# A change to a kernel

A Trainium2 kernel in raw Bass. Each change is traced through the code before it is run; then its result is given, and at the end why.

## The inputs

From the reference program:

~~~python
D_MODEL = 1024
BATCH = 1
SEQ = 256
DEPTH = 2
N_MIXERS = 2
N_POOL_GROUPS = 4
POOL_GROUP = D_MODEL // N_POOL_GROUPS
POOL_WINDOWS = (2, 4, 8, 16)
N_HEADS = 16
QK_NOPE = 64
QK_ROPE = 32
V_HEAD = 64
Q_LORA = D_MODEL // 4
KV_LORA = D_MODEL // 8
ROPE_THETA = 10000.0
D_FF = 11 * D_MODEL // 4
Q_BLOCK = 128
EPS = 1e-6
N_MOD = 9
N_POOL_LAYERS = (DEPTH + 1) // 2
N_MLA_LAYERS = DEPTH // 2
ATTN_SCALE = (QK_NOPE + QK_ROPE) ** -0.5
DEPTH_2 = 1
CONV_DIM = 512
CONV_WIDTH = 3
NSA_HEADS = 8
NSA_KV_GROUPS = 2
NSA_HPG = NSA_HEADS // NSA_KV_GROUPS
NSA_HEAD_DIM = 64
NSA_DIM = NSA_HEADS * NSA_HEAD_DIM
CMP_LEN = 32
CMP_STRIDE = 16
CMP_HIDDEN = 256
SLC_LEN = 64
SLC_TOPN = 8
SLC_FORCE_BONUS = 1e6
WINDOW = 512
NSA_QBLOCK = 64
GDN_HEADS = 4
GDN_HEAD_DIM = 128
GDN_DIM = GDN_HEADS * GDN_HEAD_DIM
GDN_CONV = 4
GDN_CHUNK = 64
N_BRANCH = 3
BRANCH_DIM = 512
D_IN = 3 * CONV_DIM + NSA_DIM + 6 * NSA_KV_GROUPS * NSA_HEAD_DIM + 3 * NSA_HEADS + 4 * GDN_DIM + 2 * GDN_HEADS
def setup_inputs(seed=0):
    out = dict(first_inputs(seed))
    for name, value in second_inputs(seed + 1).items():
        if name != "x":
            out[name + "_2"] = value
    return out
def setup_inputs(seed=0):
    import zlib
    import numpy as np
    out = dict(_drawn_inputs(seed))
    spreads = {}
    factors = {'pool_b': 3.349,
     'mla_q_norm': 4.126,
     'norm_mix_2': 5.455,
     'nsa_qk_gain_2': 57.127,
     'cmp_pe_2': 64.0,
     'gdn_a_log_2': 3.159,
     'gdn_out_gain_2': 64.0,
     'b_gate_2': 24.499,
     'norm_ffn_2': 19.041,
     'b_router_group_2': 26.766,
     'b_router_expert_2': 57.524,
     'cmp_w1_2': 3.42,
     'cmp_w2_2': 3.11}
    for name, (base, spread) in spreads.items():
        noise = np.random.default_rng([zlib.crc32(name.encode()), seed]).standard_normal(out[name].shape)
        drawn = base * np.exp(spread * noise) if base else spread * noise
        out[name] = __import__('jax').numpy.asarray(drawn.astype(out[name].dtype))
    for name, factor in factors.items():
        out[name] = (out[name] * factor).astype(out[name].dtype)
    return out
~~~

## The kernel

This version passes the check below. Parts that the changes do not touch are left out, as marked.

~~~python
from contextlib import ExitStack
import concourse.bass as bass
from concourse import mybir
F32 = mybir.dt.float32
ALU = mybir.AluOpType
ACT = mybir.ActivationFunctionType
AX = mybir.AxisListType
P = 128
S = 256
D = 1024
KT = D // P
TT = S // P
SLOT = KT * P
CHUNK = 3 * SLOT
RING = 6
EPS = 1e-6
DEPTH = 2
NF = 2816 // P
HEADS = 16
MLA_SCALE = (64 + 32) ** -0.5
NSA_T = 4
NCMP = 15
GH = 4
NU = GH * TT
E = 32
# ... lines 26 to 35 stand in the diff
    _at += _c
NCHUNK = _at
COLS = {}
NCOL = 0
for _n, _c in [("c", 8), ("ada_b", 144), ("norm_g", 96), ("pool_b", 8), ("pool_scale", 8),
               ("norm_mix", 8), ("norm_ffn", 8), ("b_gate", 24), ("q_norm", 2), ("kv_norm", 1),
               ("conv_a", 12), ("conv_g", 48), ("qk_gain", 4), ("out_gain", 1), ("pe", 32),
# ... lines 43 to 47 left out
def build(nc, stream, cols_d, ident_d, x_d, out_d):
    ctx = ExitStack()
    with ctx:
# ... lines 51 to 53 left out
        def sem(name):
            if name not in names:
                names[name] = ctx.enter_context(nc.semaphore(name))
            return names[name]
        ring = sb("ring", [P, RING, CHUNK])
        X = sb("X", [P, KT, S])
        H = sb("H", [P, KT, S])
        mem = sb("mem", [P, 26, 1024])
# ... lines 62 to 64 left out
        mod = sb("mod", [P, DEPTH, 72])
        modA = sb("modA", [P, DEPTH, 3, KT])
        modC = sb("modC", [P, DEPTH, 3, KT])
        silc = sb("silc", [P, KT])
# ... lines 69 to 75 left out
        psS = ctx.enter_context(nc.psum_tensor("psS", [P, 2, 512], F32))
        ident, ones, before = cst[:, 0:P], cst[:, P:2 * P], cst[:, 2 * P:3 * P]
        iota = cst[:, 3 * P:3 * P + CAP]
        def blk(i, n=1):
            return mem[:, i:i + n, :].rearrange("p a b -> p (a b)")
        def tiles(i, n=1, w=S):
            return blk(i, n).rearrange("p (t s) -> p t s", s=w)
        def col(name, i, n=1):
            a = COLS[name][0] + i
            return cols[:, a:a + n]
# ... lines 86 to 91 stand in the diff
            if isinstance(i, int):
                eng.wait_ge(full[(n + i) % RING], 16 * ((n + i) // RING + 1))
            else:
                eng.wait_ge(full[n % RING], i * 16 // RING + 16 * (n // RING + 1))
        class Chain:
            def __init__(self, eng, name):
                self.eng, self.name, self.n = eng, name, {}
            def link(self, ins, name=None):
                name = name or self.name
                self.n[name] = self.n.get(name, 0) + 1
                ins.then_inc(sem(name), 1)
                self.eng.wait_ge(sem(name), self.n[name])
        def pre_cols(n):
            if n < 6:
                i, s = divmod(n, 3)
                return (lambda k: modA[:, i, s, k:k + 1]), (lambda k: mod[:, i, 24 * s + k:24 * s + k + 1])
            name = "norm_mix" if n == 6 else "norm_ffn"
            return (lambda k: col(name, k)), None
        block = ctx.enter_context(nc.Block())
        @block.sync
        def _(sp):
            sp.dma_start(cols[:, :], cols_d).then_inc(sem("cols_in"), 16)
            sp.dma_start(cst[:, :], ident_d).then_inc(sem("cst_in"), 16)
            for j in range(RING):
                sp.dma_start(ring[:, j, :], stream[j, :, :]).then_inc(full[j], 16)
                if j == 2:
                    sp.dma_start(X[:, :, :], x_d).then_inc(sem("x_in"), 16)
            whole = NCHUNK // RING * RING
            with sp.Fori(1, NCHUNK // RING) as r:
                i = r * RING
                for j in range(RING):
                    sp.wait_ge(chunk_used, i + (j + 1 - RING))
                    sp.dma_start(ring[:, j, :], stream[bass.ds(i + j, 1), :, :].rearrange("o p n -> (o p) n")).then_inc(full[j], 16)
            for n in range(whole, NCHUNK):
                sp.wait_ge(chunk_used, n + 1 - RING)
                sp.dma_start(ring[:, n % RING, :], stream[n, :, :]).then_inc(full[n % RING], 16)
# ... lines 128 to 130 left out
        LAT, CQN, QN, QR, ROT, KRM = tiles(4), tiles(5), tiles(6, 2), tiles(8), tiles(9), tiles(10)
# ... lines 132 to 176 left out
        msk = BASE["msk"]
        def mask(a, n=P):
            return chunk(msk, a, a + n)
        NSA_UNITS = [(t, y, g) for t in range(NSA_T) for y in range(3) for g in range(2)]
        @block.tensor
        def _(pe):
# ... lines 183 to 200 stand in the diff
                for k in range(KT):
                    last = mm(psS[:, 0, 0:S], ones, SQ[:, k, :], start=(k == 0), stop=(k == KT - 1))
                last.then_inc(sem("pre_sum"), 1)
            def post_norm(n):
                for k in range(KT):
                    if k % 2 == 0:
# ... lines 207 to 216 stand in the diff
                        for k in range(KT):
                            if isinstance(i, int) and f == 0 and u == 0:
                                pe.wait_ge(h_ready, 8 * norm + k + 1)
                            last = mm(psG[:, t % 2, u * S:(u + 1) * S],
# ... lines 221 to 246 stand in the diff
                pe.wait_ge(sem("pooled"), 1)
                for m in range(KT):
                    g, dt = divmod(m, 2)
                    for k in range(2):
                        a = (g * 4 + dt * 2 + k) * P
                        last = mm(psA[:, m // 2, (m % 2) * S:(m % 2 + 1) * S], chunk(c, a, a + P),
                                  SQ[:, 2 * g + k, :], start=(m % 2 == 0 and k == 0),
                                  stop=(k == 1))
                last.then_inc(chunk_used, 1)
# ... lines 256 to 271 left out
            def mla():
                c = BASE["mla"]
                for m in range(4):
                    cc, s = c + m // 3, m % 3
                    arrived(pe, cc)
                    for k in range(KT):
                        if m == 0:
                            pe.wait_ge(h_ready, 8 * 4 + k + 1)
                        last = mm(psA[:, m, 0:S], chunk(cc, s * SLOT + k * P, s * SLOT + k * P + P),
                                  H[:, k, :], start=(k == 0), stop=(k == KT - 1))
                    if m == 2:
                        last.then_inc(chunk_used, 1)
                last.then_inc(sem("mla_lat"), 1)
                pe.wait_ge(sem("mla_sq"), 1)
                for k in range(2):
                    mm(psS[:, 0, 0:S], ones, ROT[:, k, :], start=(k == 0), stop=(k == 1))
                mm(psS[:, 1, 0:S], ones, ROT[:, 2, :], start=True, stop=True).then_inc(sem("mla_sum"), 1)
                pe.wait_ge(sem("mla_cqn"), 1)
                for m in range(12):
# ... lines 291 to 293 left out
                    for k in range(2):
                        j = 2 * m + k
                        cc, a = (c + 1, SLOT + j * P) if j < 16 else (c + 2, (j - 16) * P)
                        if j in (0, 16):
                            arrived(pe, cc)
                        last = mm(psA[:, b, 0:S], chunk(cc, a, a + P), CQN[:, k, :],
                                  start=(k == 0), stop=(k == 1))
                    if m == 7:
                        last.then_inc(chunk_used, 1)
# ... lines 303 to 308 left out
                arrived(pe, c + 3)
                pe.wait_ge(sem("mla_q"), 3)
                rot = chunk(c + 3, 2 * SLOT + 512, 2 * SLOT + 640)
# ... lines 312 to 319 left out
                def prep(h):
                    if h >= 1:
                        pe.wait_ge(sem("mla_ql"), h)
                    a = SLOT + h * P
                    ins = mm(psS[:, 0, 0:S], chunk(c + 2, a, a + P), QN[:, h // 2, :], start=True, stop=True)
                    ins.then_inc(sem("mla_qlps"), 1)
# ... lines 326 to 347 left out
                def up(h):
# ... lines 349 to 353 left out
                    last = mm(psS[:, 1, 0:S], chunk(c + 3, h * P, h * P + P), OL[:, h % 2, :],
                              start=(h % 2 == 0), stop=(h % 2 == 1))
                    last.then_inc(sem("mla_up"), 1)
                attention(HEADS, "mla_", prep, scores, blocks, product, lambda h: up(h - 1))
                up(HEADS - 1)
                pe.wait_ge(sem("mla_up"), HEADS)
                pe.sem_inc(chunk_used, 2)
                pe.wait_ge(sem("mla_o"), HEADS // 2)
                for m in range(KT):
                    cc, s = c + 4 + m // 3, m % 3
                    arrived(pe, cc)
                    for k in range(KT):
                        last = mm(psA[:, m // 2, (m % 2) * S:(m % 2 + 1) * S],
                                  chunk(cc, s * SLOT + k * P, s * SLOT + k * P + P), MO[:, k, :],
                                  start=(m % 2 == 0 and k == 0), stop=(k == KT - 1))
                    if s == 2 or m == KT - 1:
                        last.then_inc(chunk_used, 1)
            def hybrid_in():
                c = BASE["hyb"]
                for m in range(40):
                    cc, s, j = c + m // 3, m % 3, m // 2
                    arrived(pe, cc)
# ... lines 376 to 385 left out
                    elif s == 2:
                        last.then_inc(chunk_used, 1)
                    if m % 2 == 1 and s == 2:
                        pe.wait_ge(sem("u_ps"), j + 1)
                        pe.sem_inc(chunk_used, 1)
# ... lines 391 to 395 left out
                last.then_inc(chunk_used, 1)
            def nsa():
# ... lines 398 to 442 left out
                pe.sem_inc(chunk_used, 3)
# ... lines 444 to 465 left out
                def product(u):
                    t, y, g = NSA_UNITS[u]
                    first, final = (y == 0 and g == 0), (y == 2 and g == 1)
# ... lines 469 to 478 left out
            def gdn():
# ... lines 480 to 556 left out
                last.then_inc(chunk_used, 1)
            def merge():
# ... lines 559 to 561 left out
                for j in range(24):
# ... lines 563 to 575 left out
                    if s == 1:
                        pe.wait_ge(sem("mrg_ps"), j + 1)
                        pe.sem_inc(chunk_used, 1)
                c = BASE["out"]
                for m in range(KT):
# ... lines 581 to 588 left out
                    if s == 2:
                        last.then_inc(chunk_used, 1)
                last.then_inc(sem("hyb_acc"), 1)
            def router():
# ... lines 593 to 599 left out
                last.then_inc(chunk_used, 1)
# ... lines 601 to 608 left out
                mm(psS[:, 0, E:2 * E], ones, ASG[:, 0, :], start=False, stop=True).then_inc(sem("rt_cnt"), 1)
# ... lines 610 to 614 left out
            def sparse():
                c0 = BASE["moe"]
                def gather(r, p):
# ... lines 618 to 622 left out
                    for k in range(KT):
                        for t in range(TT):
                            off = t * E * CAP + p * P
                            src = SEL[:, bass.ds(r * (3 * P) + off, P)] if not isinstance(r, int) else SEL[:, off:off + P]
# ... lines 627 to 629 left out
                def gate_up(r, p, e):
                    if e == 0:
                        pe.wait_ge(sem("sp_xe"), r * 3 + (p + 1))
                    if p:
                        pe.wait_ge(sem("sp_act"), r * 6 + (2 * p - 1 + e))
                    c = c0 + 8 * p
                    for f in range(FE):
                        for u in range(2):
                            slot = 8 * e + 2 * f + u
                            if slot % 3 == 0 or slot == 8:
                                arrived(pe, c + slot // 3, r * 24)
                            for k in range(KT):
                                last = mm(psS[:, e, u * S + f * CAP:u * S + (f + 1) * CAP], piece(c, slot, k),
                                          XE[:, k, e * CAP:(e + 1) * CAP],
                                          start=(f == 0 and u == 0 and k == 0), stop=(k == KT - 1))
                            if slot % 3 == 2:
                                last.then_inc(chunk_used, 1)
                    last.then_inc(sem("sp_gu"), 1)
                def down(r, p):
                    pe.wait_ge(sem("sp_act"), r * 6 + (2 * p + 2))
                    if p < NP - 1 or not isinstance(r, int):
                        pe.wait_ge(sem("sp_xe"), r * 3 + (p + 2))
                    c = c0 + 8 * p
                    for e in range(2):
                        for f in range(FE):
                            slot = 16 + 4 * e + f
                            if slot % 3 == 0:
                                arrived(pe, c + slot // 3, r * 24)
                            for m in range(KT):
                                last = mm(psG[:, m // 4, (m % 4) * P + e * CAP:(m % 4) * P + (e + 1) * CAP],
                                          piece(c, slot, m), HACT[:, e, f * CAP:(f + 1) * CAP],
                                          start=(e == 0 and f == 0 and m % 4 == 0), stop=(f == FE - 1))
                            if slot % 3 == 2:
                                last.then_inc(chunk_used, 1)
# ... lines 664 to 668 left out
                def scatter(r, p, final=False):
                    pe.wait_ge(sem("sp_ys"), r * 3 + (p + 1))
                    for m in range(KT):
                        src = SELGT[:, bass.ds(r * (3 * S) + p * S, S)] if not isinstance(r, int) else \
                            SELGT[:, p * S:(p + 1) * S]
                        last = mm(psA[:, m // 2, (m % 2) * S:(m % 2 + 1) * S], YS[:, m * P:(m + 1) * P], src,
                                  start=(isinstance(r, int) and p == 0 and m % 2 == 0), stop=final)
                    return last
                def step(r, p):
                    gate_up(r, p, 0)
                    if p:
                        turn(r, p - 1)
                    gate_up(r, p, 1)
                    if not isinstance(r, int) or p < NP - 1:
# ... lines 683 to 685 left out
                    down(r, p)
# ... lines 687 to 700 left out
                with pe.Fori(0, 4) as r:
# ... lines 702 to 706 left out
                scatter(0, NP - 1, final=True).then_inc(sem("moe_acc"), 1)
            def dense():
                c0, t0 = BASE["moe"], 4 * NF
# ... lines 710 to 723 left out
                def step(r, p):
                    c, n = c0 + 8 * p, t0 + 8 * p
                    for j in range(8):
                        pe.wait_ge(sem("act_ready"), r * 24 + (n + j - 1))
                        for u in range(2):
                            slot = 2 * j + u
                            if slot % 3 == 0:
                                arrived(pe, c + slot // 3, r * 24)
# ... lines 732 to 734 left out
                            if slot % 3 == 2 and u == 0:
                                last.then_inc(chunk_used, 1)
                        last.then_inc(sem("gu_ready"), 1)
                        if (2 * j + 1) % 3 == 2:
                            pe.wait_ge(sem("gu_ready"), r * 24 + (n + j + 1))
                            pe.sem_inc(chunk_used, 1)
                    for j in range(8):
                        slot = 16 + j
                        if slot % 3 == 0:
                            arrived(pe, c + slot // 3, r * 24)
                        pe.wait_ge(sem("act_ready"), r * 24 + (n + j + 1))
                        for m in range(KT):
                            first = isinstance(r, int) and p == 0 and j == 0 and m % 2 == 0
                            last = mm(psA[:, m // 2, (m % 2) * S:(m % 2 + 1) * S], piece(c, slot, m), HD[:, j, :],
                                      start=first, stop=(j == 7))
                        if slot % 3 == 2:
                            last.then_inc(chunk_used, 1)
                step(0, 0)
                with pe.Fori(0, 5) as r:
                    for j in range(3):
# ... lines 755 to 774 stand in the diff
            post_norm(4)
            pre_norm(5)
            ffn(BASE["ffn3"], 3 * NF, NF, 5)
            post_norm(5)
            pre_norm(6)
            hybrid_in()
# ... lines 781 to 793 left out
        def _(ac):
            A = nc.scalar.activation
            ch = Chain(ac, "act_step")
            def root(dst, ps, scale):
                A(dst, ps, ACT.Sqrt, bias=eps[:, 0:1], scale=scale).then_inc(sem("root_ready"), 1)
# ... lines 799 to 803 left out
            def post_norm(n):
                for b in range(4):
                    ac.wait_ge(sem("y_ready"), 4 * n + b + 1)
                    A(SQ[:, 2 * b:2 * b + 2, :], Y[:, 2 * b:2 * b + 2, :], ACT.Square).then_inc(sem("post_sq"), 1)
                ac.wait_ge(sem("post_sum"), n + 1)
                root(rstd[:, :], psS[:, 0, 0:S], 1.0 / D)
            def ffn(t0, nf):
                def one(i, t):
                    ac.wait_ge(sem("gu_ready"), i + (t + 1))
                    if t >= 2:
                        ac.wait_ge(sem("act_ready"), i + (t - 1))
                    A(sg[:, t % 2, :], psG[:, t % 2, 0:S], ACT.Silu).then_inc(sem("silu_ready"), 1)
                one(0, t0)
                one(0, t0 + 1)
                with ac.Fori(0, nf - 2, 2) as i:
                    one(i, t0 + 2)
                    one(i, t0 + 3)
# ... lines 821 to 838 left out
            def mla():
# ... lines 840 to 848 left out
                for g in range(3):
                    if g < 2:
                        ac.wait_ge(sem("mla_qps"), 1) if g == 0 else ac.wait_ge(chunk_used, BASE["mla"] + 2)
# ... lines 852 to 876 left out
            def hybrid_in():
# ... lines 878 to 888 left out
                ac.wait_ge(chunk_used, BASE["hyb"] + 14)
# ... lines 890 to 915 left out
            def gdn():
                ac.wait_ge(sem("gdn_z"), 1)
                A(AL, col("a_log", 0, 4), ACT.Exp)
                ch.link(A(EGC, GX, ACT.Abs))
                ch.link(A(EGC, EGC, ACT.Exp, scale=-1.0))
                A(EGC, EGC, ACT.Ln, bias=ones[:, 0:1]).then_inc(sem("gdn_ln"), 1)
# ... lines 922 to 947 left out
                ac.wait_ge(chunk_used, msk + 1)
                root(blk(0).rearrange("p (b n) -> p b n", b=2), psA[:, 0:2, :], 1.0 / P)
            def merge():
                for j in range(24):
# ... lines 952 to 955 left out
                    A(sg[:, j % 2, :], psG[:, j % 2, 0:S], ACT.Sigmoid,
                      bias=col("b_gate", 8 * r + m)).then_inc(sem("mrg_sig"), 1)
# ... lines 958 to 963 left out
            def sparse():
# ... lines 965 to 967 left out
                with ac.Fori(0, NP) as p:
# ... lines 969 to 971 left out
                    ac.wait_ge(chunk_used, p * 8 + (BASE["moe"] + 8))
                    A(YT.rearrange("p (b m) s -> p b (m s)", b=2), psG[:, :, :], ACT.Copy).then_inc(sem("sp_yt"), 1)
            def dense():
# ... lines 975 to 977 left out
                ffn(4 * NF, E * FE)
            ac.wait_ge(sem("cols_in"), 16)
            A(silc[:, :], col("c", 0, 8), ACT.Silu).then_inc(sem("silc_ready"), 1)
            pre_norm(0)
            ffn(0, NF)
            post_norm(0)
            pre_norm(1)
            post_norm(1)
            pre_norm(2)
            ffn(NF, NF)
            post_norm(2)
            pre_norm(3)
            ffn(2 * NF, NF)
            post_norm(3)
            pre_norm(4)
            mla()
            post_norm(4)
            pre_norm(5)
            ffn(3 * NF, NF)
            post_norm(5)
# ... lines 998 to 1007 left out
                sparse()
            with ac.Else():
                dense()
            ac.wait_ge(sem("moe_acc"), 1)
        @block.vector
        def _(ve):
# ... lines 1014 to 1027 stand in the diff
                ve.wait_ge(sem("root_ready"), n)
                roots.link(V.reciprocal(dst, dst))
            def pre_norm(n):
                V.tensor_tensor(SQ[:, 4:8, :], X[:, 4:8, :], X[:, 4:8, :], ALU.mult).then_inc(sem("pre_sq_dve"), 1)
                root(rstd[:, :])
                scale, shift = pre_cols(n)
                for b in range(2):
                    link(V.tensor_tensor(H[:, 4 * b:4 * b + 4, :], X[:, 4 * b:4 * b + 4, :],
                                         rstd[:, None, :].to_broadcast([P, 4, S]), ALU.mult))
                    for k in range(4 * b, 4 * b + 4):
                        if shift is None:
                            ins = V.tensor_scalar(H[:, k, :], H[:, k, :], scale(k), None, ALU.mult)
                        else:
                            ins = V.tensor_scalar(H[:, k, :], H[:, k, :], scale(k), shift(k), ALU.mult, ALU.add)
                        ins.then_inc(h_ready, 1)
            def post_norm(n, done, layer, s, from_acc=True):
                if from_acc:
                    ve.wait_ge(chunk_used, done)
                    for b in range(4):
                        V.tensor_copy(Y[:, 2 * b:2 * b + 2, :], psA[:, b, :].rearrange("p (a s) -> p a s", a=2))\
                            .then_inc(sem("y_ready"), 1)
                root(rstd[:, :])
                for k in range(KT):
                    last = V.scalar_tensor_tensor(Y[:, k, :], Y[:, k, :], modC[:, layer, s, k:k + 1], rstd[:, :],
# ... lines 1052 to 1063 stand in the diff
                iot = iota[:, None, :].to_broadcast([P, E, CAP])
                for t in range(TT):
                    sel = SEL[:, t * E * CAP:(t + 1) * E * CAP].rearrange("p (e s) -> p e s", s=CAP)
                    last = V.tensor_tensor(sel, iot, POS[:, t, :, None].to_broadcast([P, E, CAP]), ALU.is_equal)
                link(last, "sp_sel")
                for t in range(TT):
                    sel = SEL[:, t * E * CAP:(t + 1) * E * CAP].rearrange("p (e s) -> p e s", s=CAP)
# ... lines 1071 to 1088 left out
                with ve.Fori(0, NP - 2) as r:
# ... lines 1090 to 1097 left out
            def dense():
# ... lines 1099 to 1101 left out
                with ve.Fori(0, NP) as p:
                    for j in range(8):
                        t = 4 * NF + j
                        ve.wait_ge(sem("silu_ready"), p * 8 + (t + 1))
                        V.tensor_tensor(sg[:, t % 2, :], sg[:, t % 2, :],
                                        GB[:, bass.ds(p * (2 * S) + (j // FE) * S, S)], ALU.mult)\
# ... lines 1108 to 1111 left out
            def pool():
                c = BASE["pool"]
                arrived(ve, c)
# ... lines 1115 to 1120 left out
                link(V.tensor_tensor(pb[:, :, 1:w], pa[:, :, 0:w - 1], pa[:, :, 1:w], ALU.add))
                link(V.tensor_tensor(pa[:, 2:8, 1:w - 1], pb[:, 2:8, 0:w - 2], pb[:, 2:8, 2:w], ALU.add))
                link(V.tensor_tensor(pb[:, 4:8, 2:w - 2], pa[:, 4:8, 0:w - 4], pa[:, 4:8, 4:w], ALU.add))
                link(V.tensor_tensor(pa[:, 6:8, 4:w - 4], pb[:, 6:8, 0:w - 8], pb[:, 6:8, 8:w], ALU.add))
                for g in range(4):
                    src = (pb, pa, pb, pa)[g]
                    inv = chunk(c, 2048 + g * S, 2048 + (g + 1) * S)
# ... lines 1128 to 1131 left out
                ve.wait_ge(chunk_used, c + 1)
                for m in range(KT):
                    last = V.tensor_scalar(Y[:, m, :], psA[:, m // 2, (m % 2) * S:(m % 2 + 1) * S],
                                           col("pool_b", m), col("pool_scale", m), ALU.add, ALU.mult)
                    if m % 2 == 1:
                        last.then_inc(sem("y_ready"), 1)
            def attention(n, p, first, finish):
                for u in range(-1, n):
                    if u + 1 < n:
                        v = u + 1
                        ve.wait_ge(sem(p + "score"), v + 1)
                        first(v)
# ... lines 1144 to 1149 left out
            def mla():
                c = BASE["mla"]
                root(rstd[:, :])
                for k in range(2):
                    V.scalar_tensor_tensor(CQN[:, k, :], LAT[:, k, :], col("q_norm", k), rstd[:, :],
                                           ALU.mult, ALU.mult)
                root(CQN[:, 3, :])
                link(V.scalar_tensor_tensor(CQN[:, 2, :], LAT[:, 2, :], col("kv_norm", 0), CQN[:, 3, :],
                                            ALU.mult, ALU.mult), "mla_cqn")
                ve.wait_ge(sem("mla_rot"), 1)
                arrived(ve, c + 3)
                cos = chunk(c + 3, 2 * SLOT, 2 * SLOT + S)
                sin = chunk(c + 3, 2 * SLOT + S, 2 * SLOT + 2 * S)
# ... lines 1163 to 1165 left out
                link(V.tensor_tensor(QR, QR, ROT, ALU.add))
# ... lines 1167 to 1169 left out
                link(V.tensor_tensor(LAT[:, 3, :], LAT[:, 3, :], ROT[:, 0, :], ALU.add))
# ... lines 1171 to 1174 left out
                def first(u):
# ... lines 1176 to 1187 left out
                attention(HEADS, "mla_", first, finish)
                out(HEADS - 1)
            def small():
# ... lines 1191 to 1204 left out
                for y in range(2):
                    pe_ = col("pe", 16 * y, 16)
                    for g in range(2):
# ... lines 1208 to 1210 left out
                        V.tensor_tensor(BL[y][:, :, g, :], src, pe_[:, :, None].to_broadcast([P, 16, NCMP]),
                                        ALU.add).then_inc(sem("blocks_ready"), 1)
# ... lines 1213 to 1215 left out
            def nsa():
# ... lines 1217 to 1246 left out
                def first(u):
# ... lines 1248 to 1268 left out
            def gdn():
# ... lines 1270 to 1345 left out
                link(V.scalar_tensor_tensor(blk(3), blk(3), col("out_gain", 0), blk(0), ALU.mult, ALU.mult))
                link(V.tensor_tensor(blk(15), blk(3), blk(13), ALU.mult), "yg_ready")
            def merge():
                for j in range(24):
# ... lines 1350 to 1354 left out
                    else:
                        link(V.tensor_tensor(act[:, 0, :], sg[:, j % 2, :], ps, ALU.mult), "mrg_out")
                        link(V.tensor_tensor(Y[:, m, :], Y[:, m, :], act[:, 0, :], ALU.add),
# ... lines 1358 to 1360 left out
            def add_acc():
                for b in range(4):
                    last = V.tensor_tensor(X[:, 2 * b:2 * b + 2, :], X[:, 2 * b:2 * b + 2, :],
                                           psA[:, b, :].rearrange("p (a s) -> p a s", a=2), ALU.add)
                link(last, "x_ready")
            def router():
# ... lines 1367 to 1384 left out
                ve.wait_ge(chunk_used, BASE["out"] + 3)
                rt = psS[:, 1, 0:72].rearrange("p (t c) -> p t c", t=2)
                b36 = col("b_rt", 0, 36)[:, None, :].to_broadcast([P, 2, 36])
                link(V.tensor_tensor(LGT, rt, b36, ALU.add))
# ... lines 1389 to 1396 left out
                for t in range(2):
# ... lines 1398 to 1401 left out
                    link(V.tensor_tensor(LE[:, t, :].rearrange("p (g e) -> p g e", g=4),
                                         LE[:, t, :].rearrange("p (g e) -> p g e", g=4), o4, ALU.add))
# ... lines 1404 to 1406 left out
                link(V.tensor_reduce(Z[:, 2], EXL, AX.X, ALU.add))
                first_max(LE, W32, O1, 3, 32)
                link(V.scalar_tensor_tensor(T1, O1, -2.0, LE, ALU.mult, ALU.add))
                first_max(T1, W32, O2, 4, 32)
                link(V.tensor_tensor(ASG, O1, O2, ALU.add), "rt_asg")
                link(V.tensor_tensor(Z[:, 5], Z[:, 3], Z[:, 4], ALU.add))
# ... lines 1413 to 1417 left out
                link(V.tensor_tensor(O2, O2, Z[:, 4].to_broadcast([P, 2, 32]), ALU.mult))
                link(V.tensor_tensor(G3, O1, O2, ALU.add), "rt_gate")
                ve.wait_ge(sem("rt_cnt"), 1)
                link(V.tensor_tensor(POS, ASG, psS[:, 0, 0:2 * E].rearrange("p (t e) -> p t e", t=2), ALU.mult))
                link(V.tensor_reduce(blk(22)[:, 128:129], blk(22)[:, 64:128], AX.X, ALU.max), "rt_max1")
                link(V.tensor_scalar(POS, POS, -1.0, None, ALU.add))
# ... lines 1424 to 1453 stand in the diff
            nsa()
            gdn()
            merge()
            pre_norm(7)
            router()
            n = ve.value_load(most[0:1, 0:1], min_val=0, max_val=S)
# ... lines 1460 to 1466 left out
        def _(po):
            for lev in range(7):
                if lev == 0:
                    po.wait_ge(sem("gdn_ltout"), 1)
                    po.wait_ge(sem("gdn_l"), 1)
                    arrived(po, msk)
# ... lines 1473 to 1481 left out
def _slots(w):
    import numpy as np
    k, m = w.shape
    w = w.reshape(k // P, P, m // P, P).transpose(2, 1, 0, 3)
    return [np.ascontiguousarray(w[i]).reshape(P, -1) for i in range(m // P)]
def _pack_stream(a):
    import numpy as np
    out = np.zeros((NCHUNK, P, CHUNK), np.float32)
    def put(name, parts, at=0):
        c, w = BASE[name], at
        for p in parts:
            n = p.shape[1]
            while n:
                q, o = divmod(w, CHUNK)
# ... lines 1496 to 1509 stand in the diff
    put("pool", [pw, np.broadcast_to(inv.astype(np.float32).reshape(1, -1), (P, 1024))])
    w = a["mla_w_in"][0]
    w = np.concatenate([w[:, :384]] + [w[:, 384:416]] * 4, axis=1)
    uq = a["mla_w_uq"][0]
    uq = np.concatenate([uq[:, :, :64].reshape(256, 1024), uq[:, :, 64:].reshape(256, 512)], axis=1)
    uq = uq.reshape(2, P, 12, P).transpose(1, 2, 0, 3).reshape(P, 24 * P)
    uk = np.zeros((P, HEADS, P), np.float32)
    uv = np.zeros((P, HEADS, P), np.float32)
# ... lines 1518 to 1521 left out
    ang = np.arange(S, dtype=np.float32)[None, :] * \
        (1.0 / (np.float32(10000.0) ** (np.arange(0, 32, 2, dtype=np.float32) / 32)))[:, None].astype(np.float32)
    cos = np.tile(np.cos(ang).astype(np.float32), (8, 1))
    sin = np.tile(np.sin(ang).astype(np.float32), (8, 1))
    rot = np.zeros((P, P), np.float32)
# ... lines 1527 to 1531 left out
    put("mla", _slots(w) + [uq, uk.reshape(P, -1), uv.reshape(P, -1), cos, sin, rot])
    put("mla", _slots(a["mla_w_o"][0]), 4 * CHUNK)
    w = a["w_in_2"][0]
    ua, uq_, ukv, ung, ugq, uz, ub, uaa = np.split(w, np.cumsum([1536, 512, 768, 24, 1536, 512, 4]), axis=1)
    uq_ = uq_.reshape(D, 2, 4, 64).transpose(0, 2, 1, 3).reshape(D, 512)
    kv = ukv.reshape(D, 6, 2, 64)
    dup = [kv[:, y, g] for y in (0, 1) for g in (0, 1) for _ in (0, 1)]
    rest = [kv[:, y].reshape(D, P) for y in range(2, 6)]
    big = np.concatenate([ua, uq_] + dup + rest + [ugq, uz], axis=1)
    small = np.concatenate([ung, ub, uaa], axis=1).reshape(KT, P, 32).transpose(1, 0, 2).reshape(P, 256)
    put("hyb", _slots(big) + [small])
    w1 = a["cmp_w1_2"][0].reshape(2, 16, P, 256).transpose(0, 2, 1, 3).reshape(2, P, 4096)
    w2 = np.zeros((2, P, 2, 2, P), np.float32)
    for g in range(2):
        w2[:, :, :, g, 64 * g:64 * g + 64] = a["cmp_w2_2"][0].reshape(2, 2, P, 64).transpose(0, 2, 1, 3)
    put("cmp", [w1[0], w1[1], w2[0].reshape(P, 512), w2[1].reshape(P, 512)])
    m = np.zeros((P, CHUNK), np.float32)
    q = np.arange(P)
    for i in range(TT):
        dist = (q + P * i)[:, None] - np.arange(S)[None, :]
        m[:, i * S:(i + 1) * S] = np.where(dist >= 0, -dist, -1e33)
        dc = (q + P * i)[:, None] - (np.arange(NCMP) * 16 + 31)[None, :]
        m[:, M_OK + 2 + i * NCMP:M_OK + 2 + (i + 1) * NCMP] = np.where(dc >= 0, -dc, -1e33)
        m[:, M_OK + i] = (dc >= 0).any(axis=1)
# ... lines 1556 to 1564 left out
    put("msk", [m])
    gate = a["w_gate_2"][0].reshape(KT, P, 3, KT, P)
    br = a["w_branch_2"][0].reshape(3, 512, D).copy()
    br[1] = br[1].reshape(2, 4, 64, D).transpose(1, 0, 2, 3).reshape(512, D)
    br = br.reshape(3, 4, P, KT, P)
    for j in range(24):
        mt, r = divmod(j, 3)
        c, s = BASE["mrg"] + j // 2, j % 2
        out[c, :, s * SLOT:(s + 1) * SLOT] = gate[:, :, r, mt].transpose(1, 0, 2).reshape(P, SLOT)
        out[c, :, 2 * SLOT + s * 512:2 * SLOT + s * 512 + 512] = br[r, :, :, mt].transpose(1, 0, 2).reshape(P, 512)
    wr = np.concatenate([a["w_router_group_2"][0], a["w_router_expert_2"][0]], axis=1)
    put("out", _slots(a["w_out_2"][0]) + [wr.reshape(KT, P, 36).transpose(1, 0, 2).reshape(P, 288)])
    o = out[BASE["moe"]:].reshape(NP, 8, P, 3, SLOT)
    gu = [a[n][0].reshape(E, KT, P, FE, P) for n in ("w_expert_gate_2", "w_expert_up_2")]
    down = a["w_expert_down_2"][0].reshape(E, FE, P, SLOT)
    for e in range(2):
        for f in range(FE):
            for u in range(2):
                slot = 8 * e + 2 * f + u
                o[:, slot // 3, :, slot % 3] = gu[u][e::2, :, :, f].transpose(0, 2, 1, 3).reshape(NP, P, SLOT)
            slot = 16 + 4 * e + f
            o[:, slot // 3, :, slot % 3] = down[e::2, f]
    return out
def _pack_cols(a):
    import numpy as np
    out = np.zeros((P, NCOL), np.float32)
    def put(name, v):
        i, j = COLS[name]
        out[:, i:j] = v
    def by_channel(v):
        return v.reshape(-1, P).T
    put("c", by_channel(a["c"]))
    put("ada_b", by_channel(a["ada_b"]))
    put("norm_g", by_channel(a["norm_g"]))
    for name, key in (("pool_b", "pool_b"), ("pool_scale", "pool_scale"), ("norm_mix", "norm_mix_2"),
# ... lines 1600 to 1602 left out
        put(name, by_channel(a[key]))
    put("qk_gain", np.concatenate([a["nsa_qk_gain_2"][0].T] * 2, axis=0))
    put("pe", a["cmp_pe_2"][0].reshape(2, 16, P).transpose(2, 0, 1).reshape(P, 32))
    put("b_rt", np.concatenate([a["b_router_group_2"][0], a["b_router_expert_2"][0]])[None, :])
    put("a_log", a["gdn_a_log_2"][0][None, :])
    put("dt", a["gdn_dt_bias_2"][0][None, :])
    return out
def _consts():
    import numpy as np
    q = np.arange(P)
    return np.concatenate([np.eye(P), np.ones((P, P)), q[:, None] <= q[None, :],
                           np.broadcast_to(np.arange(CAP), (P, CAP))], axis=1).astype(np.float32)
def kernel(**inputs):
    import numpy as np
    import concourse.bacc as bacc
    from concourse.bass_utils import run_bass_kernel_spmd as run
    a = {k: np.asarray(v) for k, v in inputs.items()}
    arrays = {
# ... lines 1621 to 1623 left out
        "x_in": np.ascontiguousarray(a["x"][0].T.reshape(KT, P, S).transpose(1, 0, 2)),
# ... lines 1625 to 1630 left out
    y = np.asarray(r.results[0]["x_out"])
    return np.ascontiguousarray(y.transpose(1, 0, 2).reshape(D, S).T)[None]
~~~

## The check

Each version is built for the chip and then run in the instruction-level simulator with its race detector on. The run must end, and the outputs must be finite and agree with the reference within bounds. A version can fail by a data race, a semaphore race, a deadlock, NaN or inf, wrong values, a read of memory that it has not written, or a refusal by the build. The simulator fills memory that was never written with NaN and refuses most reads of bytes that still belong to an earlier tile.

## Change 1, to the kernel above

~~~diff
--- before.py
+++ after.py
@@ -26,10 +26,13 @@
 FE = 4
 NP = E // 2
 CAP = 64
-STAGES = [("ada0", 24), ("ffn0", NF), ("pool", 1), ("ffn1", NF), ("ada1", 24), ("ffn2", NF),
+ADA = [6, 18, 18, 6]
+STAGES = [("ada", ADA[0]), ("ffn0", NF + ADA[1]), ("pool", 1), ("ffn1", NF + ADA[2]), ("ffn2", NF + ADA[3]),
           ("mla", 7), ("ffn3", NF), ("hyb", 14), ("cmp", 3), ("msk", 1), ("mrg", 12), ("out", 3),
           ("moe", E * FE)]
 BASE = {}
+def ffn_pos(f, na):
+    return f + min(max(f - 1, 0), na)
 _at = 0
 for _n, _c in STAGES:
     BASE[_n] = _at
@@ -86,6 +89,7 @@
         def chunk(n, a=0, b=CHUNK):
             return ring[:, n % RING, a:b]
         Y, SQ = tiles(0, 2), tiles(2, 2)
+        ADP = blk(24)[:, 0:6 * P].rearrange("p (b m n) -> p b m n", b=2, m=3)
         chunk_used, h_ready, x_ready = sem("chunk_used"), sem("h_ready"), sem("x_ready")
         full = [sem(f"chunk_full{j}") for j in range(RING)]
         def arrived(eng, n, i=0):
@@ -183,18 +187,13 @@
             def mm(out, lhsT, rhs, start, stop):
                 return nc.tensor.matmul(out, lhsT, rhs, start=start, stop=stop, skip_group_check=True)
             pe.wait_ge(sem("cst_in"), 16)
-            def ada(layer):
-                c0 = BASE[f"ada{layer}"]
-                pe.wait_ge(sem("silc_ready"), 1)
-                with pe.Fori(0, 24, RING) as i:
-                    for j in range(RING):
-                        arrived(pe, c0 + j, i)
-                        for m in range(3):
-                            for k in range(KT):
-                                last = mm(psS[:, 0, bass.ds(i * 3 + (3 * j + m), 1)],
-                                          chunk(c0 + j, m * SLOT + k * P, m * SLOT + k * P + P),
-                                          silc[:, k:k + 1], start=(k == 0), stop=(k == KT - 1))
-                        last.then_inc(chunk_used, 1)
+            def ada(n, t, i=0):
+                pe.wait_ge(sem("ada_prod"), i + (n + t + 1))
+                for m in range(3):
+                    at = psS[:, 1, 3 * t + m:3 * t + m + 1] if isinstance(i, int) else \
+                        psS[:, 1, bass.ds(i * 3 + (3 * t + m), 1)]
+                    last = mm(at, ADP[:, (n + t) % 2, m, :], ones[:, 0:1], start=True, stop=True)
+                last.then_inc(chunk_used, 1)
             def pre_norm(n):
                 pe.wait_ge(sem("pre_sq_act"), n + 1)
                 pe.wait_ge(sem("pre_sq_dve"), n + 1)
@@ -207,10 +206,10 @@
                         pe.wait_ge(sem("post_sq"), 4 * n + k // 2 + 1)
                     last = mm(psS[:, 0, 0:S], ones, SQ[:, k, :], start=(k == 0), stop=(k == KT - 1))
                 last.then_inc(sem("post_sum"), 1)
-            def ffn(c0, t0, nf, norm):
-                def gate_up(i, f):
-                    c, t = c0 + f, t0 + f
-                    arrived(pe, c, i)
+            def ffn(c0, t0, nf, norm, na=0, n=0):
+                def gate_up(i, f, shift=0):
+                    c, t = c0 + f + shift, t0 + f
+                    arrived(pe, c, i if isinstance(i, int) or not looped else i * 2)
                     if t >= 2:
                         pe.wait_ge(sem("act_ready"), i + (t - 1))
                     for u in range(2):
@@ -221,26 +220,36 @@
                                       chunk(c, u * SLOT + k * P, u * SLOT + k * P + P), H[:, k, :],
                                       start=(u == 0 and k == 0), stop=(u == 1 and k == KT - 1),)
                     last.then_inc(sem("gu_ready"), 1)
-                def down(i, f, first=False, final=False):
-                    c, t = c0 + f, t0 + f
+                def down(i, f, shift=0, first=False, final=False):
+                    c, t = c0 + f + shift, t0 + f
                     pe.wait_ge(sem("act_ready"), i + (t + 1))
                     for m in range(KT):
                         last = mm(psA[:, m // 2, (m % 2) * S:(m % 2 + 1) * S],
                                   chunk(c, 2 * SLOT + m * P, 2 * SLOT + m * P + P), act[:, t % 2, :],
                                   start=(first and m % 2 == 0), stop=final)
                     last.then_inc(chunk_used, 1)
+                looped = False
                 gate_up(0, 0)
                 gate_up(0, 1)
                 down(0, 0, first=True)
-                whole = (nf - 2) // RING
-                with pe.Fori(0, whole * RING, RING) as i:
-                    for j in range(RING):
-                        gate_up(i, 2 + j)
-                        down(i, 1 + j)
-                for f in range(2 + whole * RING, nf):
-                    gate_up(0, f)
-                    down(0, f - 1)
-                down(0, nf - 1, final=True)
+                whole = (nf - 2) // RING * RING
+                looped = True
+                if na:
+                    with pe.Fori(0, na, RING) as i:
+                        for j in range(RING):
+                            gate_up(i, 2 + j, j + 1)
+                            down(i, 1 + j, j)
+                            ada(n, j, i)
+                looped = False
+                if na < whole:
+                    with pe.Fori(na, whole, RING) as i:
+                        for j in range(RING):
+                            gate_up(i, 2 + j, na)
+                            down(i, 1 + j, na)
+                for f in range(2 + whole, nf):
+                    gate_up(0, f, na)
+                    down(0, f - 1, na)
+                down(0, nf - 1, na, final=True)
             def pool():
                 c = BASE["pool"]
                 arrived(pe, c)
@@ -755,20 +764,19 @@
                         step(r, 1 + j)
                 pe.wait_ge(chunk_used, NCHUNK)
                 pe.sem_inc(sem("moe_acc"), 1)
-            ada(0)
+            for t in range(ADA[0]):
+                ada(0, t)
             pre_norm(0)
-            ffn(BASE["ffn0"], 0, NF, 0)
+            ffn(BASE["ffn0"], 0, NF, 0, ADA[1], 6)
             post_norm(0)
             pre_norm(1)
             pool()
             post_norm(1)
             pre_norm(2)
-            ffn(BASE["ffn1"], NF, NF, 2)
+            ffn(BASE["ffn1"], NF, NF, 2, ADA[2], 24)
             post_norm(2)
-            pe.wait_ge(sem("root_ready"), 6)
-            ada(1)
             pre_norm(3)
-            ffn(BASE["ffn2"], 2 * NF, NF, 3)
+            ffn(BASE["ffn2"], 2 * NF, NF, 3, ADA[3], 42)
             post_norm(3)
             pre_norm(4)
             mla()
@@ -1014,14 +1022,29 @@
             V = nc.vector
             ch = Chain(ve, "dve_step")
             link = ch.link
-            def ada(layer):
-                ve.wait_ge(chunk_used, BASE[f"ada{layer}"] + 24)
-                link(V.tensor_tensor(mod[:, layer, :], psS[:, 0, 0:72], col("ada_b", 72 * layer, 72), ALU.add))
-                m = mod[:, layer, :].rearrange("p (s q k) -> p s q k", s=3, q=3)
-                g = col("norm_g", 48 * layer, 48).rearrange("p (s q k) -> p s q k", s=3, q=2)
-                V.scalar_tensor_tensor(modA[:, layer], m[:, :, 1, :], 1.0, g[:, :, 0, :], ALU.add, ALU.mult)
-                link(V.scalar_tensor_tensor(modC[:, layer], m[:, :, 2, :], 1.0, g[:, :, 1, :], ALU.add, ALU.mult))
-                link(V.tensor_scalar(modC[:, layer, 0:3:2], modC[:, layer, 0:3:2], 0.5, None, ALU.mult))
+            def ada(n, c, t, i=0, used=None):
+                arrived(ve, c, i if isinstance(i, int) else i * 2)
+                if used is not None:
+                    ve.wait_ge(chunk_used, (i if isinstance(i, int) else i * 2) + used)
+                out = ADP[:, (n + t) % 2]
+                w = chunk(c).rearrange("p (m k n) -> p m k n", m=3, k=KT)
+                V.tensor_scalar(out, w[:, :, 0, :], silc[:, 0:1], None, ALU.mult).then_inc(sem("ada_step"), 1)
+                for k in range(1, KT):
+                    ve.wait_ge(sem("ada_step"), i * (KT - 1) + ((n + t) * (KT - 1) + k))
+                    V.scalar_tensor_tensor(out, w[:, :, k, :], silc[:, k:k + 1], out, ALU.mult, ALU.add)\
+                        .then_inc(sem("ada_step" if k < KT - 1 else "ada_prod"), 1)
+            def mod_out(layer, a, n):
+                link(V.tensor_tensor(mod[:, layer, a:a + n], psS[:, 1, 0:n],
+                                     col("ada_b", 72 * layer + a, n), ALU.add))
+                for s in range(3):
+                    for q, out in ((1, modA), (2, modC)):
+                        end = 24 * s + 8 * q + 8
+                        if a < end <= a + n:
+                            link(V.scalar_tensor_tensor(out[:, layer, s, :], mod[:, layer, end - 8:end], 1.0,
+                                                        col("norm_g", 48 * layer + 16 * s + 8 * (q - 1), 8),
+                                                        ALU.add, ALU.mult))
+                            if q == 2 and s != 1:
+                                link(V.tensor_scalar(out[:, layer, s, :], out[:, layer, s, :], 0.5, None, ALU.mult))
             roots = Chain(ve, "root_used")
             def root(dst):
                 n = roots.n.get("root_used", 0) + 1
@@ -1052,12 +1075,20 @@
                                                   ALU.mult, ALU.mult)
                 link(last)
                 link(V.tensor_tensor(X[:, :, :], X[:, :, :], Y, ALU.add), "x_ready")
-            def ffn(t0, nf):
+            def ffn(c0, t0, nf, na=0, n=0):
                 def one(i, t):
                     ve.wait_ge(sem("silu_ready"), i + (t + 1))
                     V.tensor_tensor(act[:, t % 2, :], sg[:, t % 2, :], psG[:, t % 2, S:2 * S],
                                     ALU.mult).then_inc(sem("act_ready"), 1)
-                with ve.Fori(0, nf, 2) as i:
+                if na:
+                    one(0, t0)
+                    with ve.Fori(0, na, RING) as i:
+                        for j in range(RING):
+                            one(i, t0 + 1 + j)
+                            ada(n, c0 + 2 + 2 * j, j, i, c0 + 2 * j - 1)
+                    one(0, t0 + na + 1)
+                    na += 2
+                with ve.Fori(na, nf, 2) as i:
                     one(i, t0)
                     one(i, t0 + 1)
             def sparse():
@@ -1424,30 +1455,39 @@
                 ve.wait_ge(sem("rt_max1t"), 1)
                 link(V.tensor_reduce(blk(22)[0:1, 130:131], psS[0:1, 0, 256:256 + P], AX.X, ALU.max))
                 link(V.tensor_copy(most[0:1, 0:1], blk(22)[0:1, 130:131]), "rt_flag")
-            ve.wait_ge(sem("x_in"), 16)
             V.memset(eps[:, :], EPS)
             ve.wait_ge(sem("cols_in"), 16)
-            ada(0)
+            ve.wait_ge(sem("x_in"), 16)
             link(V.memset(st[:, :], 0.0), "x_ready")
+            ve.wait_ge(sem("silc_ready"), 1)
+            for t in range(ADA[0]):
+                ada(0, t, t, 0, t - 1 if t >= 2 else None)
+            ve.wait_ge(chunk_used, ADA[0])
+            mod_out(0, 0, 18)
             pre_norm(0)
-            ffn(0, NF)
-            post_norm(0, BASE["ffn0"] + NF, 0, 0)
+            ffn(BASE["ffn0"], 0, NF, ADA[1], 6)
+            ve.wait_ge(chunk_used, BASE["pool"])
+            mod_out(0, 18, 54)
+            post_norm(0, BASE["pool"], 0, 0)
             pre_norm(1)
             ve.wait_ge(h_ready, 16)
             pool()
             post_norm(1, 0, 0, 1, from_acc=False)
             pre_norm(2)
-            ffn(NF, NF)
-            post_norm(2, BASE["ffn1"] + NF, 0, 2)
-            ada(1)
+            ffn(BASE["ffn1"], NF, NF, ADA[2], 24)
+            ve.wait_ge(chunk_used, BASE["ffn2"])
+            mod_out(1, 0, 54)
+            post_norm(2, BASE["ffn2"], 0, 2)
             pre_norm(3)
-            ffn(2 * NF, NF)
-            post_norm(3, BASE["ffn2"] + NF, 1, 0)
+            ffn(BASE["ffn2"], 2 * NF, NF, ADA[3], 42)
+            ve.wait_ge(chunk_used, BASE["mla"])
+            mod_out(1, 54, 18)
+            post_norm(3, BASE["mla"], 1, 0)
             pre_norm(4)
             mla()
             post_norm(4, BASE["mla"] + 7, 1, 1)
             pre_norm(5)
-            ffn(3 * NF, NF)
+            ffn(BASE["ffn3"], 3 * NF, NF)
             post_norm(5, BASE["ffn3"] + NF, 1, 2)
             pre_norm(6)
             small()
@@ -1496,14 +1536,19 @@
                 k = min(n, CHUNK - o)
                 out[c + q, :p.shape[0], o:o + k] = p[:, p.shape[1] - n:p.shape[1] - n + k]
                 w, n = w + k, n - k
-    for i in range(DEPTH):
-        put(f"ada{i}", _slots(a["ada_w"][i]))
+    ada = np.stack(_slots(a["ada_w"][0]) + _slots(a["ada_w"][1])).reshape(-1, 3, P, SLOT)
+    ada = ada.transpose(0, 2, 1, 3).reshape(-1, P, CHUNK)
+    out[0:ADA[0]] = ada[0:ADA[0]]
+    for j in range(3):
+        a0 = sum(ADA[:j + 1])
+        for t in range(ADA[j + 1]):
+            out[BASE[f"ffn{j}"] + 2 + 2 * t] = ada[a0 + t]
     for j in range(4):
         w_in, w_out = a["ffn_w_in"][j // 2, j % 2], a["ffn_w_out"][j // 2, j % 2]
         up = w_in.reshape(KT, P, 2, NF, P)
-        o = out[BASE[f"ffn{j}"]:BASE[f"ffn{j}"] + NF].reshape(NF, P, 3, SLOT)
-        o[:, :, 0:2] = up.transpose(3, 1, 2, 0, 4).reshape(NF, P, 2, SLOT)
-        o[:, :, 2] = w_out.reshape(NF, P, SLOT)
+        at = [BASE[f"ffn{j}"] + ffn_pos(f, ADA[j + 1] if j < 3 else 0) for f in range(NF)]
+        both = up.transpose(3, 1, 2, 0, 4).reshape(NF, P, 2 * SLOT)
+        out[at] = np.concatenate([both, w_out.reshape(NF, P, SLOT)], axis=2)
     pw = a["pool_w"][0].reshape(4, 2, P, 2, P).transpose(2, 0, 3, 1, 4).reshape(P, 2048)
     t = np.arange(S)
     inv = np.stack([1.0 / (np.clip(t + w // 2, 0, S) - np.clip(t - w // 2, 0, S)) for w in (2, 4, 8, 16)])
~~~

### Trace

1. The diff, in order.
   - STAGES becomes "ada" 6, ffn0 40, pool 1, ffn1 40, ffn2 28. `ffn_pos` is new.
   - `ADP` is a view of `blk(24)`, 768 of its 1024 floats, as [P,2,3,128].
   - PE `ada` becomes three matmuls per chunk from ADP into `psS[:, 1, ...]`, gated by `ada_prod`.
   - PE `ffn` takes `na, n`, interleaves the ada chunks, and shifts chunk numbers.
   - The PE main sequence loses `ada(1)` and its wait on `root_ready` 6.
   - DVE `ada` does the per-partition products, with semaphores `ada_step` and `ada_prod`. `mod_out` replaces the modulation epilogue.
   - DVE `ffn` interleaves. The main sequence has new waits and call places.
   - `_pack_stream` lays out the chunks to match.

2. Does the stream length or a later BASE move? Before: 24+22+1+22+24+22 = 115 chunks ahead of "mla". After: 6+40+1+40+28 = 115. BASE["mla"] and NCHUNK stand, so the later ring slots and `chunk_used` constants stand too. The new bases are ffn0 6, pool 46, ffn1 47, ffn2 87.

3. Do the packed positions match the PE's? `ffn_pos` with na=18 gives f=0→0, 1→1, 2→3, 3→5, 19→37, 20→38, 21→39. Ada t goes to 2+2t, so 2..36, filling 40 places with no overlap.
   - PE `gate_up(i, 2 + j, j + 1)` uses c0+3+2j, and `down(i, 1 + j, j)` uses c0+1+2j. A trip advances 12 chunks, two ring rounds, so the static slot holds.
   - `arrived(..., i * 2)` gives 12r·16/6 = 32r, two DMAs per slot per trip. Correct.
   - For na=6 (ffn2) the second loop runs i=6,12. The first gate is f=8 at c0+2+6 with i=6, which is 14 = `ffn_pos(8,6)`. Its down is f=7 at 13. Correct.
   - Tail f=20,21 uses shift na with i=0. Here `whole` is 18 for NF=22, and for na=18 the second loop is skipped.

4. Is `chunk_used` still in stream order? PE order is down 0 (place 0), gate 2, down 1 (place 1), ada 0 (place 2), gate 3, down 2 (place 3), ada 1 (place 4). The increments follow the stream. Gate 2+j reads place 3+2j when 1+2j places are released, and the SP has been allowed to load up to place 6+2j. Enough.

5. May the SP overwrite an ada chunk while DVE reads it? PE increments after `ada_prod`, which the k=7 instruction raises. That instruction waited on `ada_step` for k=6, and so on back to k=0. Every DVE read of the chunk is finished by then.

6. The `ada_step` counts: each tile raises it 7 times (the k=0 product and k=1..6), and k=7 raises `ada_prod`. The wait is `i * (KT - 1) + ((n + t) * (KT - 1) + k)`. Tile 0, k=1 waits 1; k=7 waits 7. Tile 6 (n=6, t=0), k=1 waits 43, after 42 earlier increments plus its own. Trip i=6, t=0 waits 42+42+1 = 85, and 12 tiles give 84. Exact. The Vector pages state that a same-engine read after write needs a semaphore; each in-place step has one.

7. ADP reuse: tile t writes slot (n+t)%2, last read by tile t-2. In the prologue t=2 waits `chunk_used` 1, tile 0's release. In the loop, from j=2 on, `c0 + 2 * j - 1` is the release of place 2j-2, which holds tile j-2. On trip 2 at j=0, 12+c0-1 is the release of place c0+10, tile 4. Right. At j=0, i=0 in ffn0 the wait is 5, releasing tile 4, and tile 6 shares slot 0. Correct.

8. Can DVE and PE block each other? DVE: act t0, act t0+1, ada 0, act t0+2, ada 1, act t0+3, ada 2. PE: gates 0, 1, down 0, gate 2 (needs acts through t0), down 1 (needs act t0+1), ada 0, gate 3, down 2, ada 1. Ada 1 on DVE waits c0+1, which down 0 gives. Act t0+3 needs gate 3, which follows ada 0, already produced. Ada 2 waits c0+3, which PE's ada 0 gives. No cycle. At the end na=18 covers acts to t0+18, then t0+19, then `Fori(20, 22, 2)`. With na=6: to t0+6, t0+7, then 8..21. All 22 are counted.

9. Do the matmul and layout give the same sums? ADP[p,n] is the sum over k of w·silc, and `ones[:, 0:1]` as moving sums over p into a [128,1] column. `_slots` is (k n) per partition, and the chunk is (m k n). `silc` is guarded by `ve.wait_ge(sem("silc_ready"), 1)`. Operands are SBUF fp32, output PSUM fp32. Each column is one `start=True` matmul; the Trainium skill's PSUM page says that clears bits, not data, so earlier columns survive.

10. PSUM bank 1: columns i*3+3t+m run 0..53 over 18 tiles, 0..17 over 6. Who reads? `mod_out`, after `chunk_used` 6, 46, 87 and 115, when all those matmuls have completed. The next ada writes follow `ada_prod` from DVE instructions after the linked reads. The sums and `root` use bank 0, so the removed `root_ready` 6 wait guarded a write that no longer exists. `pre_norm(3)` still waits `pre_sq_dve`, raised after post_norm 2's root was used. MLA's own use of bank 1 comes after h_ready of norm 4, which DVE raises after the last `mod_out`.

11. `mod_out` ends: (0,0,18) gives end 16, modA s0, which pre_norm 0 needs with mod 0..7. (0,18,54) gives 24, 40, 48, 64, 72; mod 16,17 for end 24 were written earlier. (1,0,54) gives 16, 24, 40, 48; (1,54,18) gives 64, 72. Each precedes its use: post_norm 0 needs modC s0, pre_norm 5 needs modA s2 of layer 1. The norm_g index 48·layer+16s+8(q-1) equals the old (s q k) view, and halving falls on s=0,2.

12. Start-up: `x_ready` still gets one link, after `x_in`. The eps memset precedes that link on DVE, and its first reader comes through `pre_sq_dve`. Is `blk(24)` live for something else during ffn0..2? Y and SQ are blocks 0 to 3; pool's `pa`/`pb` lines are left out, but pool runs on DVE between ada phases, with PE's ADP reads already released. The declarations left out cannot be checked. The one-trip loop in ffn2 works with either an int or a register i.

13. Forecast: no fault found. The riskiest access is the DVE overwrite of ADP while PE may still read it, closed by `ve.wait_ge(chunk_used, ... + used)` at tile t-2's release or later. The remainder is the left-out lines and the builder's handling of the many register expressions. A pass is expected.

Verdict before the run: it passes the check (chance of passing: 88 in 100).

### Result

The version passed the check.

## Why change 1 passed

A near version failed with a data race:

~~~text
RaceCondition: Single-core race (core 0)
READ(mem) without proper synchronization with prior op WRITE(mem) which is DVE instruction #121, but this READ is only synchronized with DVE instructions through #118.
Prior Instruction I-8142 : DVE TensorScalarPtr wait:S[chunk_used]>=R[DVE_tmp_8139] out=[dt.float32@mem_set+24576:[[26624, 128], [1, 384]]] in=[dt.float32@ring_set+6144:[[18432, 128], [1024, 3], [1, 128]], dt.float32@silc_set:[[8, 128], [1, 1]]] op0=AluOpType.mult reverse0=False op1=AluOpType.bypass reverse1=False apply_transpose=False is_tensor_scalar_addr=False is_scalar_tensor_tensor=False is_tensor_tensor_scan=False negate_second_output=False  update:S[dve_step]++1
[cut]
~~~

From that version to this one:

~~~diff
--- before.py
+++ after.py
@@ -1029,10 +1029,9 @@
                 out = ADP[:, (n + t) % 2]
                 w = chunk(c).rearrange("p (m k n) -> p m k n", m=3, k=KT)
-                link(V.tensor_scalar(out, w[:, :, 0, :], silc[:, 0:1], None, ALU.mult))
+                V.tensor_scalar(out, w[:, :, 0, :], silc[:, 0:1], None, ALU.mult).then_inc(sem("ada_step"), 1)
                 for k in range(1, KT):
-                    ins = V.scalar_tensor_tensor(out, w[:, :, k, :], silc[:, k:k + 1], out, ALU.mult, ALU.add)
-                    if k < KT - 1:
-                        link(ins)
-                ins.then_inc(sem("ada_prod"), 1)
+                    ve.wait_ge(sem("ada_step"), i * (KT - 1) + ((n + t) * (KT - 1) + k))
+                    V.scalar_tensor_tensor(out, w[:, :, k, :], silc[:, k:k + 1], out, ALU.mult, ALU.add)\
+                        .then_inc(sem("ada_step" if k < KT - 1 else "ada_prod"), 1)
             def mod_out(layer, a, n):
                 link(V.tensor_tensor(mod[:, layer, a:a + n], psS[:, 1, 0:n],
~~~

The place most easily broken is the in-place accumulation `out` inside `ve.Fori(0, na, RING)`. Each k step reads what the previous step wrote, so each trip needs its own wait value. `ve.wait_ge(sem("ada_step"), i * (KT - 1) + ((n + t) * (KT - 1) + k))` has the trip register in it. With KT - 1 = 7 increments per tile, trip i=6 in ffn0 at t=0, k=1 waits 85 after 84 earlier increments.

The near version used `link`, whose `self.n[name]` is counted once, when the Python code builds the loop. On a second trip the same constant is already met, so the wait orders nothing.

The message fits: writer #121 is the `mult` into `mem_set+24576`, slot 0 of ADP, raising `dve_step`. Counting DVE instructions from 1 puts 64 before the ffn, act t0 as 65, trip one as 66 to 119, then act 120 and #121, the second trip's first product. #118 is the last linked step of trip one. The reader is cut off; likely it is the k=1 `scalar_tensor_tensor`. The rule comes from the code and the message; the Vector page of the Trainium skill also says a same-engine read after write needs a semaphore.

The trace in hindsight. The forecast was right. Step 6 decided it: it ran the `ada_step` wait into trip i=6 and found 85 against 84 earlier increments, which is the point the near version lost. Step 13 ranks the ADP overwrite against PE as riskiest, while the near run broke on the DVE accumulation; step 7's release counts hold on recount. Step 12 left `blk(24)` and the declarations open as left-out lines; the result settles for the simulator that nothing there broke the check. It also settles that the register expressions build.

To carry over. When a counted wait on a semaphore that is not reset between trips is put inside a hardware loop, check that its value contains the trip register: a counter advanced in Python gives a constant that later trips meet at once. Run the count into the second trip.
